# A change to a kernel

A Trainium2 kernel in Tile for eight cores. Each change is traced through the code before it is run; then its result is given, and at the end why.

## The inputs

From the reference program:

~~~python
D_MODEL = 1024
BATCH = 1
SEQ = 256
DEPTH = 2
HEAD_DIM = 64
N_HEADS_A = 4
N_HEADS_B = 6
N_HEADS_C = 6
WIDTH_A = N_HEADS_A * HEAD_DIM
WIDTH_B = N_HEADS_B * HEAD_DIM
WIDTH_C = N_HEADS_C * HEAD_DIM
MIX_WIDTH = WIDTH_A + WIDTH_B + WIDTH_C
DIFF_DIM = HEAD_DIM // 2
ROPE_THETA = 500000.0
ROPE_FRACTION = 4
Q_BLOCK = 128
DILATED_CONFIGS = ((128, 1), (512, 4), (2048, 16))
SW_BLOCK = 64
GRID_W = 64
NA_ROWS_MAX = 8
NA_COLS = 16
D_FF_DENSE = 2816
N_EXPERTS = 8
TOP_K = 2
D_FF_EXPERT = 3584
N_DENSE = (DEPTH + 1) // 2
N_MOE = DEPTH // 2
DEEPNORM_ALPHA = (2 * DEPTH) ** 0.25
DEEPNORM_BETA = (8 * DEPTH) ** -0.25
LN_EPS = 1e-5
NEG = -1e30
kernel_name = 'hybrid_diff_dilated_natten_moe_encoder'
_drawn_inputs = setup_float32
def setup_float32(seed: int = 0) -> dict:
    key = jax.random.key(0)
    ks = jax.random.split(key, 18)
    D = D_MODEL
    f32 = jnp.float32
    def nrm(k, shape, scale):
        return jax.random.normal(k, shape, f32) * scale
    col_scale = np.ones(3 * MIX_WIDTH, np.float32)
    off = 0
    for w in (WIDTH_A, WIDTH_B, WIDTH_C):
        col_scale[off + 2 * w: off + 3 * w] = DEEPNORM_BETA
        off += 3 * w
    return {
        'x': nrm(ks[0], (BATCH, SEQ, D), 1.0),
        'w_in': nrm(ks[1], (DEPTH, D, 3 * MIX_WIDTH), D ** -0.5) * jnp.asarray(col_scale),
        'w_out': nrm(ks[2], (DEPTH, MIX_WIDTH, D), MIX_WIDTH ** -0.5 * DEEPNORM_BETA),
        'beta_mix': 1.0 + nrm(ks[3], (DEPTH, MIX_WIDTH), 0.02),
        'diff_lambda': nrm(ks[4], (DEPTH, 4, DIFF_DIM), 0.1),
        'diff_norm_g': 1.0 + nrm(ks[5], (DEPTH, HEAD_DIM), 0.02),
        'na_rpb': nrm(ks[6], (DEPTH, N_HEADS_C, 2 * NA_ROWS_MAX - 1, 2 * NA_COLS - 1), 0.02),
        'ln1_g': 1.0 + nrm(ks[7], (DEPTH, D), 0.02),
        'ln1_b': nrm(ks[8], (DEPTH, D), 0.02),
        'ln2_g': 1.0 + nrm(ks[9], (DEPTH, D), 0.02),
        'ln2_b': nrm(ks[10], (DEPTH, D), 0.02),
        'ffn_w_gate': nrm(ks[11], (N_DENSE, D, D_FF_DENSE), D ** -0.5),
        'ffn_w_up': nrm(ks[12], (N_DENSE, D, D_FF_DENSE), D ** -0.5),
        'ffn_w_down': nrm(ks[13], (N_DENSE, D_FF_DENSE, D), D_FF_DENSE ** -0.5 * DEEPNORM_BETA),
        'moe_w_router': nrm(ks[14], (N_MOE, D, N_EXPERTS), D ** -0.5),
        'moe_w_gate': nrm(ks[15], (N_MOE, N_EXPERTS, D, D_FF_EXPERT), D ** -0.5),
        'moe_w_up': nrm(ks[16], (N_MOE, N_EXPERTS, D, D_FF_EXPERT), D ** -0.5),
        'moe_w_down': nrm(ks[17], (N_MOE, N_EXPERTS, D_FF_EXPERT, D), D_FF_EXPERT ** -0.5 * DEEPNORM_BETA),
    }
def setup_float32(seed=0):
    import zlib
    import numpy as np
    out = dict(_drawn_inputs(seed))
    spreads = {}
    factors = {'beta_mix': 7.239, 'diff_lambda': 3.895, 'diff_norm_g': 8.0, 'na_rpb': 64.0}
    for name, (base, spread) in spreads.items():
        noise = np.random.default_rng([zlib.crc32(name.encode()), seed]).standard_normal(out[name].shape)
        drawn = base * np.exp(spread * noise) if base else spread * noise
        out[name] = __import__('jax').numpy.asarray(drawn.astype(out[name].dtype))
    for name, factor in factors.items():
        out[name] = (out[name] * factor).astype(out[name].dtype)
    return out
def setup_inputs():
    return {k: jnp.asarray(v).astype(jnp.bfloat16) for k, v in setup_float32(0).items()}
~~~

## The kernel

This version passes the check below. Parts that the changes do not touch are left out, as marked.

~~~python
import math
import numpy as np
import ml_dtypes
import concourse.bass as bass
from concourse import mybir
BF = mybir.dt.bfloat16
F32 = mybir.dt.float32
I32 = mybir.dt.int32
ALU = mybir.AluOpType
AF = mybir.ActivationFunctionType
AX = mybir.AxisListType
ALL = [list(range(8))]
NEG = -1e30
ALPHA = 4 ** 0.25
EPS = 1e-5
GUW = 10752
NMIN = 48
S8 = ("core_a", "core_b", "hbm")
def input_shard_spec():
    return {
        "w_out": (None, S8, None),
        "beta_mix": (None, S8),
        "ffn_w_gate": (None, None, S8),
        "ffn_w_up": (None, None, S8),
        "ffn_w_down": (None, S8, None),
        "moe_w_gate": (None, None, None, S8),
        "moe_w_up": (None, None, None, S8),
        "moe_w_down": (None, None, S8, None),
    }
def _bf(a):
    return np.ascontiguousarray(np.asarray(a, np.float32).astype(ml_dtypes.bfloat16))
def _kind(core):
    return "A" if core < 2 else ("B" if core < 5 else "C")
def _log_table():
    logs = np.log(np.array([1.0, 2.0, 3.0]))
    best = None
    for c in np.linspace(-2, 2, 8001):
        v = (logs + c).astype(np.float32)
        q = v.astype(ml_dtypes.bfloat16).astype(np.float32)
        d = q - v
        err = d.max() - d.min()
        if best is None or err < best[0]:
            best = (err, q)
    return best[1]
# ... lines 45 to 48 left out
    bias = np.zeros((8, 128, 2, 256), np.float32)
# ... lines 50 to 76 left out
        sc = 32 ** -0.5 if kd == "A" else 0.125
# ... lines 78 to 97 left out
    def bits(a):
        return np.ascontiguousarray(a.reshape(8, 128, -1).astype(np.float32)).view(np.uint16)
    tab = np.concatenate([_bf(perm).view(np.uint16), _bf(bias).reshape(8, 128, 512).view(np.uint16), bits(flags), bits(rope)], 2)
    return np.ascontiguousarray(tab).view(np.float32)
def kernel(tc, ins, outs):
    nc = tc.nc
    out = outs[0]
    V, A, G, T = nc.vector, nc.scalar, nc.gpsimd, nc.tensor
# ... lines 106 to 123 left out
    with contextlib.ExitStack() as es:
        cp = es.enter_context(tc.sbuf_pool(name="const", bufs=1))
        sm = es.enter_context(tc.sbuf_pool(name="small", bufs=2))
        mw = es.enter_context(tc.sbuf_pool(name="moew", bufs=1))
        mg = es.enter_context(tc.sbuf_pool(name="moeg", bufs=6))
        pm = es.enter_context(tc.psum_pool(name="pm", bufs=4))
# ... lines 130 to 132 left out
        sp = early.enter_context(tc.sbuf_pool(name="work", bufs=1))
        def after(dma, marker):
            if marker is not None:
                tc.add_manual_dep(dma.ins, marker.ins.name, mybir.DependencyInfo(
                    mybir.DependencyClass.Sync, mybir.DependencyReason.DATA), reason="prefetch")
        def bcast(outt, int_, **kw):
            with tc.collective(replica_groups=ALL, shared_outs=[outt], sems=1) as cc:
                (recv,) = cc.sems
                inc = cc.remote_dma_broadcast_einops(outt, int_, remote_sem=recv, **kw)
                cc.wait_inc(recv, inc, acquire=[outt])
        SPD = nc.sync.dma_start
        pid = nc.sync.partition_id()
# ... lines 145 to 149 left out
        E = [mg.tile([128, GUW], BF, name=f"E{i}", tag="mg") for i in range(2)]
# ... lines 151 to 155 left out
        def load_win(l, j):
            return SPD(wins[l][:, j], ins["w_in"][l].rearrange("(k p) f -> p k f", p=128)[:, :, bass.ds(qoff + j * st, 128)])
        x = ins["x"]
        pidV = nc.vector.partition_id()
        AD = nc.scalar.dma_start
        tiny = cp.tile([128, 1], F32, name="tiny")
        V.memset(tiny[:], 0.0)
        def table(fn, marker=None):
            t_ = sm.tile([128, 1], F32, name="tt")
            a_ = A.activation(t_[:], tiny[:], fn)
            after(a_, marker)
            return a_
        tb0 = table(AF.Exp)
        cb = cp.tile([128, 320], BF, name="cb")
        ident, jrev = cb[:, 0:128], cb[:, 128:256]
        selt = cb[:, 256:320].rearrange("p (c m) -> p c m", c=2)
        xtok = sp.tile([128, 2, 1024], BF, name="xtok", tag="rcv")
# ... lines 173 to 176 left out
        tabf = sp.tile([128, 848], F32, name="tab")
# ... lines 178 to 185 left out
        rpb = [sp.tile([128, 2, 2, 256], BF, name=f"rg{l}") for l in range(2)]
        pidA = nc.scalar.partition_id()
        cheadA = (pidA - 5) * ((pidA + 3) // 8) * 2
        def load_rpb(l, hs, dma=SPD, ch=chead, cs=(0, 1), bs=(0, 1)):
            for h in hs:
                for c in cs:
                    for b in bs:
                        src = bass.AP(rt[0].tensor, (ch + h) * 465 + l * 6 * 465 + (6 - 2 * c + b) * 31 - 48, [[1, 64], [31, 4], [1, 64]])
                        d_ = dma(rpb[l][64 * b:64 * b + 64, h, c, :].rearrange("p (r k) -> p r k", r=4), src)
                        if dma is AD:
                            after(d_, tb0)
            return d_
# ... lines 198 to 200 left out
        dl = cp.tile([128, 2, 128], BF, name="dl")
        AD(dl[:], ins["diff_lambda"].rearrange("l a d -> l (a d)").partition_broadcast(128))
        bet = cp.tile([128, 2], BF, name="bet")
        AD(bet[:], ins["beta_mix"].rearrange("l p -> p l"))
        gn = cp.tile([128, 2], BF, name="gn")
# ... lines 206 to 209 left out
        xres_b = sp.tile([128, 256], BF, name="xres_b")
# ... lines 211 to 213 left out
        selqt = cp.tile([4, 128], BF, name="selqt")
        SPD(selqt[:], d_selq[:, :])
        lnp = sp.tile([4, 4, 2, 256], BF, name="lnp", tag="xa")
        for i, nm in enumerate(("ln1_g", "ln1_b", "ln2_g", "ln2_b")):
            SPD(lnp[:, i], ins[nm].rearrange("l (q f) -> q l f", q=4))
        cf = cp.tile([128, 776], F32, name="cf")
        SPD(cf[:], d_cf[:, :])
        identf, onesb, iota, onesf = cf[:, 0:128], cf[:, 128:256], cf[:, 256:768], cf[:, 768:776]
# ... lines 222 to 224 left out
        def q_(cost, fn):
            pending.append((cost, fn))
        def issue(budget, marker):
            while pending and pending[0][0] <= budget:
                cost, fn = pending.pop(0)
                budget -= cost
                after(fn(), marker)
        def issue_upto(n, marker):
            while pending and not (len(wgus) == n and pending[0][0] == 1.39 and len(pending) % 6 == 0):
                cost, fn = pending.pop(0)
                after(fn(), marker)
        wr = cp.tile([128, 8, 8], BF, name="wr")
        mb = cp.tile([128, 512], BF, name="mb")
        g2b = cp.tile([128, 2, 128], BF, name="g2b")
        upper, ones_b = mb[:, 0:128], mb[:, 128:256]
        aI = mb[:, 256:512].rearrange("p (i m) -> p i m", i=2)
        wdp = mw.tile([128, 4, 1024], BF, name="wdp")
        wgus = []
        def ld_gu(e, nm, o, h):
            if o == 0 and h == 0:
                w = mg.tile([128, GUW], BF, name="wgu", tag="mg")
                wgus.append(w)
            ks = slice(4 * h, 4 * h + 4)
            wv = wgus[e][:, 0:7680].rearrange("p (k f) -> p k f", k=8)
            d_ = SPD(wv[:, ks, o:o + 448], ins[nm][0, e].rearrange("(k p) f -> p k f", p=128)[:, ks])
            if o and h:
                merges.append((e, lambda wv=wv: G.tensor_copy(wv[:, :, 448:512], wv[:, :, 896:960])))
            return d_
        def ld_dn(e, a, n):
            return SPD(wgus[e][:, 7680:10752].rearrange("p (k f) -> p k f", k=3)[:, a:a + n], ins["moe_w_down"][0, e, a * 128:(a + n) * 128, :].rearrange("(k p) f -> p k f", p=128))
        merges = []
        def merge_upto(e, marker):
            while merges and merges[0][0] <= e:
                after(merges.pop(0)[1](), marker)
# ... lines 259 to 278 left out
        zero = cp.tile([128, 128], BF, name="zero")
        zmov = cp.tile([128, 512], BF, name="zmov")
        V.memset(zero[:], 0.0)
        V.memset(zmov[:], 0.0)
        marks = {}
        def warm(n, marker):
            pool_, tg_ = (pm, "m") if marks.get("pb_closed") else (pb, "big")
            wt_ = pool_.tile([128, 512], F32, name="warm", tag=tg_)
            for _ in range(n):
                after(T.matmul(wt_[:], zero[:], zmov[:], start=True, stop=True), marker)
        issue(5.3, None)
        warm(6, None)
        xT = sp.tile([128, 8, 256], BF, name="xT", tag="xc")
        for half in range(2):
            tp = pm.tile([128, 4, 256], BF, name="tp0", tag="m")
            for c in range(2):
                for k in range(4):
                    T.transpose(tp[:, k, c * 128:(c + 1) * 128], xtok[:, c, (half * 4 + k) * 128:(half * 4 + k + 1) * 128], ident)
            V.tensor_copy(xT[:, half * 4:half * 4 + 4, :], tp[:])
        nlam, fvec = [], []
        def make_lam(l):
            li = 0.8 - 0.6 * math.exp(-0.3 * l)
            pr = sm.tile([128, 2, 32], F32, name="pr")
            d4 = dl[:, l, :].rearrange("p (a b d) -> p a b d", a=2, b=2)
            V.tensor_tensor(pr[:], d4[:, :, 0, :], d4[:, :, 1, :], op=ALU.mult)
            ss = sm.tile([128, 2], F32, name="ss")
            V.tensor_reduce(ss[:], pr[:], axis=AX.X, op=ALU.add)
            ee = sm.tile([128, 2], F32, name="ee")
            A.activation(ee[:], ss[:], AF.Exp)
            df = sm.tile([128, 1], F32, name="df")
            V.scalar_tensor_tensor(df[:], ee[:, 1:2], -li, ee[:, 0:1], op0=ALU.add, op1=ALU.subtract)
            nl = cp.tile([128, 1], F32, name=f"nlam{l}")
            V.tensor_tensor(nl[:], df[:], flg[:, 0:1], op=ALU.mult)
            nlam.append(nl)
            t0 = sm.tile([128, 1], F32, name="t0")
            V.tensor_scalar(t0[:], gn[:, l:l + 1], 1.0 - li, -1.0, op0=ALU.mult, op1=ALU.add)
            V.tensor_scalar(t0[:], t0[:], flg[:, 0:1], 1.0, op0=ALU.mult, op1=ALU.add)
            fv = cp.tile([128, 1], F32, name=f"fv{l}")
            V.tensor_tensor(fv[:], t0[:], bet[:, l:l + 1], op=ALU.mult)
            fvec.append(fv)
        lnb = sp.tile([128, 4, 2, 256], BF, name="lnb")
        def make_lnb(mk):
            for i in range(4):
                ps = pm.tile([128, 512], F32, name="ps", tag="m")
                after(T.matmul(ps[:], selqt[:], lnp[:, i].rearrange("p a f -> p (a f)"), start=True, stop=True), mk)
                A.copy(lnb[:, i].rearrange("p a f -> p (a f)"), ps[:])
        mhalf = cp.tile([128, 1], F32, name="mhalf")
        V.memset(mhalf[:], -0.5)
        make_lam(0)
        make_lam(1)
        jrevC = sp.tile([128, 128], BF, name="jrevC")
        V.tensor_scalar(jrevC[:], jrev, flg[:, 2:3], None, op0=ALU.mult)
        def attention(l, mov, stat):
# ... lines 332 to 335 left out
            for i in (1, 0):
                ps = pm.tile([128, 256], F32, name="qk%d" % i, tag="m")
                for k in range(8):
                    mk = T.matmul(ps[:], w[:, i, k, :], mov(k), start=(k == 0), stop=(k == 7))
                    if i == 1 and k == 0:
                        first = mk
                qk.append(ps)
            v_ps = pm.tile([128, 2, 128], F32, name="v_ps", tag="m")
            for j, i in enumerate((1, 0)):
                bf = sp.tile([128, 256], BF, name="qkb%d" % i, tag="qkb%d" % i)
                A.copy(bf[:], qk[j][:])
                t1 = sp.tile([128, 256], F32, name="t1", tag="t1%d" % i)
                V.tensor_tensor(t1[:], qk[j][:], rope[:, 0, :], op=ALU.mult)
                rp = pm.tile([128, 256], F32, name="rp", tag="m")
                T.matmul(rp[:], perm, bf[:], start=True, stop=True)
                t2 = sp.tile([128, 256], F32, name="t2", tag="t2%d" % i)
                V.tensor_tensor(t2[:], rp[:], rope[:, 1, :], op=ALU.mult)
                r = sp.tile([128, 256], BF, name="qkr%d" % i, tag="qkr%d" % i)
                V.tensor_tensor(r[:], t1[:], t2[:], op=ALU.add)
                qkr.append(r)
            kr, qr = qkr
            for c in range(2):
                for k in range(8):
                    T.matmul(v_ps[:, c, :], stat(k, c), w[:, 2, k, :], start=(k == 0), stop=(k == 7))
            v_sb = sp.tile([128, 2, 128], BF, name="v_sb", tag="v_sb")
            qm = sp.tile([128, 2, 2, 256], BF, name="qm", tag="qm")
            for m in range(2):
                V.tensor_scalar(qm[:, 0, m, :], qr[:], flg[:, 3 + m:4 + m], None, op0=ALU.mult)
            for m in range(2):
                A.activation(qm[:, 1, m, :], qr[:], AF.Copy, scale=flg[:, 5 + m:6 + m])
            A.copy(v_sb[:], v_ps[:])
            p_sb = [sp.tile([128, 2, 2, 256], BF, name="p_sb%d" % h, tag="p_sb%d" % h) for h in range(2)]
            sums = [sm.tile([128, 2, 2], F32, name="sums%d" % h) for h in range(2)]
            rs = sm.tile([128, 2, 2], F32, name="rs")
            coef = sm.tile([128, 2, 2], F32, name="coef")
            nmx = [[sm.tile([128, 2], F32, name="nmx%d%d" % (h, m)) for m in range(2)] for h in range(2)]
            s0c = [sm.tile([128, 2], F32, name="s0c%d" % h) for h in range(2)]
            pc = sp.tile([128, 2, 2, 256], BF, name="pc", tag="pc")
            pT = sp.tile([128, 2, 2, 256], BF, name="pT", tag="pT")
            ssq = [sm.tile([128, 2], F32, name="ssq%d" % h) for h in range(2)]
            bas = sm.tile([128, 2, 2], F32, name="bas")
            fac = [sm.tile([128, 2], F32, name="fac%d" % h) for h in range(2)]
            osq = sp.tile([128, 2, 64], F32, name="osq", tag="osq")
            on = sp.tile([128, 2, 2, 64], BF, name="on", tag="on")
            ms_ = tc.manual_schedule(engines={mybir.EngineType.DVE, mybir.EngineType.Activation})
            ms_.__enter__()
            for h in range(2):
                for m in range(2):
                    s_ps = pb.tile([128, 2, 256], F32, name="s_ps", tag="big")
                    for c in range(2):
                        T.matmul(s_ps[:, c, :], jrev, cbias[:, c, :], start=True, stop=False)
                        T.matmul(s_ps[:, c, :], jrevC[:], rpb[l][:, h, c, :], start=False, stop=False)
                        s_last = T.matmul(s_ps[:, c, :], qm[:, h, m, c * 128:(c + 1) * 128], kr[:], start=False, stop=True)
                    V.tensor_reduce(nmx[h][m][:], s_ps[:], axis=AX.X, op=ALU.max, negate=True)
                    for c in range(2):
                        exp_i = A.activation(p_sb[h][:, m, c, :], s_ps[:, c, :], AF.Exp, bias=nmx[h][m][:, c:c + 1], accum_out=sums[h][:, m, c:c + 1])
            o_l = []
            def scale_o(h):
                V.tensor_tensor(on[:, :, h, :], o_l[h][:], fac[h][:].rearrange("p (c o) -> p c o", o=1).to_broadcast([128, 2, 64]), op=ALU.mult)
            pts = [None, None]
            def mix(h):
                V.reciprocal(rs[:, h], sums[h][:, 1])
                V.scalar_tensor_tensor(coef[:, h], sums[h][:, 0], nlam[l][:], rs[:, h], op0=ALU.mult, op1=ALU.mult)
                pts[h] = pm.tile([128, 2, 256], BF, name="pt_ps", tag="m")
                for c in range(2):
                    V.scalar_tensor_tensor(pc[:, h, c, :], p_sb[h][:, 1, c, :], coef[:, h, c:c + 1], p_sb[h][:, 0, c, :], op0=ALU.mult, op1=ALU.add)
                    for kc in range(2):
                        T.transpose(pts[h][:, kc, c * 128:(c + 1) * 128], pc[:, h, c, kc * 128:(kc + 1) * 128], ident)
            def weigh(h):
                V.tensor_copy(pT[:, h], pts[h][:])
                o_ps = pm.tile([128, 2, 64], F32, name="o_ps", tag="m")
                o_l.append(o_ps)
                for c in range(2):
                    for kc in range(2):
                        mko = T.matmul(o_ps[:, c, :], pT[:, h, kc, c * 128:(c + 1) * 128], v_sb[:, kc, 64 * h:64 * h + 64], start=(kc == 0), stop=(kc == 1))
                for c in range(2):
                    A.activation(osq[:, c, :], o_ps[:, c, :], AF.Square, accum_out=ssq[h][:, c:c + 1])
                return mko
            def norm(h):
                V.scalar_tensor_tensor(bas[:, h], ssq[h][:], flg[:, 8:9], s0c[h][:], op0=ALU.mult, op1=ALU.add)
                G.tensor_tensor(fac[h][:], bas[:, h], mhalf[:].to_broadcast([128, 2]), op=ALU.pow)
            def den2(h):
                V.scalar_tensor_tensor(s0c[h][:], sums[h][:, 0], flg[:, 1:2], sums[h][:, 0], op0=ALU.mult, op1=ALU.mult)
            warm(4, s_last)
            mix(0)
            den2(0)
            mk0 = weigh(0)
            warm(2, mk0)
            mix(1)
            den2(1)
            norm(0)
            mk1 = weigh(1)
            scale_o(0)
            warm(6, mk1)
            norm(1)
            scale_o(1)
            ot_ps = pm.tile([128, 256], BF, name="ot_ps", tag="m")
            for c in range(2):
                T.transpose(ot_ps[:, c * 128:(c + 1) * 128], on[:, c].rearrange("p h d -> p (h d)"), ident)
            oT = sp.tile([128, 256], BF, name="oT", tag="oT")
            V.tensor_scalar(oT[:], ot_ps[:], fvec[l][:], None, op0=ALU.mult)
            ms_.__exit__(None, None, None)
            return first, lambda c, hf, ps: T.matmul(ps, oT[:, c::2], w_out[:, hf * 512:(hf + 1) * 512], start=True, stop=True)
        def rs_ln(proj, xres, gi, nm, npre, pool=None):
            src = sp.tile([128, 2, 1024], BF, name="src", tag="src")
            for hf in range(2):
                for c in range(2):
                    ps = pm.tile([128, 512], F32, name="part", tag="m")
                    proj(c, hf, ps[:])
                    mk = (V.tensor_copy if c == 0 else A.copy)(src[:, c, hf * 512:(hf + 1) * 512], ps[:])
            issue(npre, mk)
            warm(6 if nm != "a" else 2, mk)
            if nm == "a":
                make_lnb(mk)
            if nm == "c":
                router_bias(mk)
            rcv = sp.tile([128, 2, 1024], BF, name="rcv" + nm, tag="rcv")
            bcast(rcv[:], src[:], rearrange="R (S t) c f -> S (R t) c f")
            stp = pm.tile([128, 2], F32, name="stp", tag="m")
            T.matmul(stp[:], onesb, flg[:, 11:13], start=True, stop=False)
            y = pm.tile([128, 256], F32, name="y", tag="m")
            for q in range(4):
                for c in range(2):
                    mky = T.matmul(y[32 * q:32 * q + 32, :], selt[:, c, :], rcv[:, c, 256 * q:256 * q + 256], start=(c == 0), stop=(c == 1))
            marks["src"] = mk
            warm(2, mky)
            z = sp.tile([128, 256], F32, name="z", tag="z")
            st2 = sm.tile([128, 2], F32, name="st2")
            V.scalar_tensor_tensor(z[:], xres[:], ALPHA, y[:], op0=ALU.mult, op1=ALU.add, accum_out=st2[:, 0:1])
            junk = sp.tile([128, 256], F32, name="junk", tag="zg")
            A.activation(junk[:], z[:], AF.Square, accum_out=st2[:, 1:2])
            T.matmul(stp[:], onesb, st2[:], start=False, stop=True)
            var = sm.tile([128, 1], F32, name="var")
            mean = sm.tile([128, 2], F32, name="mean")
            mk = V.tensor_copy(mean[:], stp[:])
            if nm != "c":
                warm(3, mk)
            V.scalar_tensor_tensor(var[:], mean[:, 0:1], mean[:, 0:1], mean[:, 1:2], op0=ALU.mult, op1=ALU.subtract, reverse1=True)
            rstd = sm.tile([128, 1], F32, name="rstd" + nm)
            G.tensor_tensor(rstd[:], var[:], mhalf[:], op=ALU.pow)
            g_, b_ = lnb[:, 2 * (gi % 2), gi // 2, :], lnb[:, 2 * (gi % 2) + 1, gi // 2, :]
            zg = sp.tile([128, 256], F32, name="zg", tag="zg")
            V.scalar_tensor_tensor(zg[:], z[:], mean[:, 0:1], g_, op0=ALU.subtract, op1=ALU.mult)
            xb = (pool or sp).tile([128, 256], BF, name="xb", tag="xb")
            V.scalar_tensor_tensor(xb[:], zg[:], rstd[:], b_, op0=ALU.mult, op1=ALU.add)
            def residual():
                xn = (pool or sp).tile([128, 256], F32, name="xn" + nm, tag="xn" + nm)
                V.scalar_tensor_tensor(xn[:], zg[:], rstd[:], b_, op0=ALU.mult, op1=ALU.add)
                return xn
            if nm == "c":
                return xb, zg, rstd
            return xb, residual
        wrf = cp.tile([128, 8, 8], F32, name="wrf")
        lgb = cp.tile([32, 8], F32, name="lgb")
        def router_bias(mk):
            after(G.tensor_copy(wrf[:], wr[:]), mk)
            bt_ps = pm.tile([128, 2, 128], BF, name="bt_ps", tag="m")
            for j in range(2):
                after(T.transpose(bt_ps[:, j, :], lnb[:, 1, 1, j * 128:(j + 1) * 128], ident), mk)
            bT = sp.tile([128, 2, 128], BF, name="bT", tag="junk2")
            A.copy(bT[:], bt_ps[:])
            lb = pm.tile([32, 8], F32, name="lb", tag="m")
            for k in range(8):
                q, j = k // 2, k % 2
                T.matmul(lb[:], bT[:, j, 32 * q:32 * q + 32], wr[:, k, :], start=(k == 0), stop=(k == 7))
            A.copy(lgb[:], lb[:])
        def gather_T(xb, nm, need_stat, npre):
            tp = pm.tile([128, 2, 128], BF, name="tp", tag="m")
            for j in range(2):
                T.transpose(tp[:, j, :], xb[:, j * 128:(j + 1) * 128], ident)
            xs = sp.tile([128, 256], BF, name="xs", tag="xs")
            mk = V.tensor_copy(xs[:].rearrange("p (q j t) -> p j q t", q=4, j=2), tp[:].rearrange("p j (q t) -> p j q t", q=4))
            issue(npre, mk)
            warm(7, mk)
            xa = sp.tile([128, 8, 256], BF, name="xa" + nm, tag="xa")
            bcast(xa[:], xs[:], repeat="R p f -> S p R f")
            mov = lambda k: xa[:, :, k * 32:(k + 1) * 32]
            if not need_stat:
                return mov, None
            xc = sp.tile([128, 8, 256], BF, name="xc" + nm, tag="xc")
            xav = xa[:].rearrange("p r (k t) -> p k r t", k=8)
            for i in range(4):
                (A.copy if i == 3 else V.tensor_copy)(xc[:, 2 * i:2 * i + 2, :].rearrange("p k (r t) -> p k r t", r=8), xav[:, 2 * i:2 * i + 2])
            stat = lambda k, c: xc[:, k, c * 128:(c + 1) * 128]
            return mov, stat
        _, proj = attention(0, lambda k: xT[:, k, :], lambda k, c: xT[:, k, c * 128:(c + 1) * 128])
        xres0 = sp.tile([128, 256], F32, name="xres0", tag="xres0")
        G.tensor_copy(xres0[:], xres_b[:])
        xb, res = rs_ln(proj, xres0, 0, "a", 4.5)
        mov, _ = gather_T(xb, "a", False, 11.4)
        xn = res()
        hF = sp.tile([128, 3, 256], BF, name="hF")
        for fc in range(3):
            n = 128 if fc < 2 else 96
            hp = pm.tile([128, 2, 256], F32, name="hp", tag="m")
            for i, wt in enumerate((wgF, wuF)):
                for k in range(8):
                    T.matmul(hp[0:n, i, :], wt[:, k, fc * 128:fc * 128 + n], mov(k), start=(k == 0), stop=(k == 7))
            th = sp.tile([128, 256], F32, name="th", tag=("z", "th1")[fc % 2])
            lastsilu = A.activation(th[0:n, :], hp[0:n, 0, :], AF.Silu)
            V.tensor_tensor(hF[0:n, fc, :], th[0:n, :], hp[0:n, 1, :], op=ALU.mult)
        table(AF.Exp, lastsilu)
        def proj_ffn(c, hf, ps):
            for fc in range(3):
                n = 128 if fc < 2 else 96
                T.matmul(ps, hF[0:n, fc, c::2], wdF[0:n, fc, hf * 512:(hf + 1) * 512], start=(fc == 0), stop=(fc == 2))
        xb, res = rs_ln(proj_ffn, xn, 1, "b", 5.0)
        mov, stat = gather_T(xb, "b", True, 18.5)
        xn = res()
        _, proj = attention(1, mov, stat)
        xb, zgc, rstdc = rs_ln(proj, xn, 2, "c", 4.0, mw)
        tf_ps = pm.tile([128, 2, 128], F32, name="tf_ps", tag="m")
        for j in range(2):
            T.transpose(tf_ps[:, j, :], zgc[:, j * 128:(j + 1) * 128], identf)
        xnT = mw.tile([128, 2, 128], F32, name="xnT")
        mk = A.copy(xnT[:], tf_ps[:])
        xt1 = mw.tile([128, 2, 1024], BF, name="xt1")
        with tc.collective(replica_groups=ALL, shared_outs=[xt1[:]], sems=1) as cc:
            (recv,) = cc.sems
            inc = 0
            for q in range(4):
                inc += cc.remote_dma_broadcast_einops(xt1[:, :, 256 * q:256 * q + 256], xb[32 * q:32 * q + 32, :], remote_sem=recv, repeat="R (t c) f -> S (R t) c f", sizes={"c": 2})
            cc.wait_inc(recv, inc, acquire=[xt1[:]])
        early.close()
        pbs.close()
        marks["pb_closed"] = True
        pg = es.enter_context(tc.psum_pool(name="pg", bufs=1))
        sp = es.enter_context(tc.sbuf_pool(name="moe", bufs=1))
        lg = pm.tile([32, 8], F32, name="lg", tag="m")
# ... lines 565 to 567 left out
        lgs = sm.tile([32, 8], F32, name="lgs")
        mk = V.scalar_tensor_tensor(lgs[:], lg[:], rstdc[0:32, :], lgb[:], op0=ALU.mult, op1=ALU.add)
        GU = []
        for i in range(4):
            t = pg.tile([128, 2, 256], F32, name=f"gu{i}")
            z_i = T.matmul(t[:].rearrange("p a f -> p (a f)"), zero[:], mb[:], start=True, stop=True)
            after(z_i, mk)
            GU.append(t)
        warm(3, mk)
        cl = cp.tile([128, 2, 8], F32, name="cl")
        bcast(cl[:], lgs[:], repeat="R (t c) f -> S (R t) c f", sizes={"c": 2})
        m8 = sm.tile([128, 2, 8], F32, name="m8")
        M = sm.tile([128, 2, 8], BF, name="M")
        for c in range(2):
            V.max(m8[:, c, :], cl[:, c, :])
        for c in range(2):
            mk = V.tensor_scalar(M[:, c, :], cl[:, c, :], m8[:, c, 1:2], None, op0=ALU.is_ge)
        issue_upto(6, mk)
        Mc = sm.tile([128, 8], F32, name="Mc")
        V.tensor_tensor(Mc[:], M[:, 0, :], M[:, 1, :], op=ALU.add)
        Eb = sm.tile([128, 16], BF, name="Eb")
        V.memset(Eb[:], 0.0)
        V.tensor_tensor_scan(Eb[:, 1:9], onesf[:, 0:8], Mc[:], 0.0, op0=ALU.mult, op1=ALU.add)
        pos = pm.tile([128, 2, 8], F32, name="pos", tag="m")
        cnt = pm.tile([128, 16], F32, name="cnt", tag="m")
        T.matmul(cnt[:, 0:9], ones_b, Eb[:, 0:9], start=True, stop=True)
        T.matmul(pos[:].rearrange("p c e -> p (c e)"), upper, M[:].rearrange("p c e -> p (c e)"), start=True, stop=False)
        T.matmul(pos[:, 0, :], ones_b, Eb[:, 0:8], start=False, stop=False)
        T.matmul(pos[:, 1, :], ones_b, Eb[:, 0:8], start=False, stop=False)
        T.matmul(pos[:, 1, :], ones_b, M[:, 0, :], start=False, stop=True)
        pm1 = sm.tile([128, 2, 8], F32, name="pm1")
        mkp = V.scalar_tensor_tensor(pm1[:], pos[:], 1.0, M[:], op0=ALU.add, op1=ALU.mult)
        warm(6, mkp)
        ph = sm.tile([128, 2], F32, name="ph")
        V.tensor_reduce(ph[:], pm1[:], axis=AX.X, op=ALU.max)
        pl = sm.tile([128, 2], F32, name="pl")
        V.tensor_reduce(pl[:], pm1[:], axis=AX.X, op=ALU.add)
        V.tensor_tensor(pl[:], pl[:], ph[:], op=ALU.subtract)
        P = sp.tile([128, 2, 512], BF, name="P", tag="obP")
        P2 = sp.tile([128, 2, 512], BF, name="P2")
        for sh in range(2):
            hs = slice(sh * 256, sh * 256 + 256)
            for c in range(2):
                V.tensor_scalar(P2[:, c, hs], iota[:, hs], pl[:, c:c + 1], None, op0=ALU.is_equal)
                marks["P%d" % sh] = V.scalar_tensor_tensor(P[:, c, hs], iota[:, hs], ph[:, c:c + 1], P2[:, c, hs], op0=ALU.is_equal, op1=ALU.add)
        cs = sm.tile([1, 16], F32, name="cs")
        after(V.tensor_copy(cs[:, 0:9], cnt[0:1, 0:9]), marks["P0"])
        ci = sp.tile([1, 16], I32, name="ci")
        V.tensor_scalar(ci[:, 0:8], cs[:, 0:8], 0.0, 512.0, op0=ALU.max, op1=ALU.min)
        V.tensor_tensor(cs[:, 0:8], cs[:, 1:9], cs[:, 0:8], op=ALU.subtract)
        V.tensor_scalar(ci[:, 8:16], cs[:, 0:8], float(NMIN), 256.0, op0=ALU.max, op1=ALU.min)
        xgp = sp.tile([128, 8, 768], BF, name="xgp", tag="xgp")
        after(G.memset(xgp[:, :, 512:768], 0.0), mkp)
        for sh in range(2):
            for kp in range(4):
                gp = pm.tile([128, 2, 256], F32, name="gp", tag="m")
                for kk in range(2):
                    k = 2 * kp + kk
                    for c in range(2):
                        T.matmul(gp[:, kk, :], xt1[:, c, k * 128:(k + 1) * 128], P[:, c, sh * 256:sh * 256 + 256], start=(c == 0), stop=(c == 1))
                xg_last = (V.tensor_copy if kp % 2 == 0 else A.copy)(xgp[:, 2 * kp:2 * kp + 2, sh * 256:sh * 256 + 256], gp[:])
        merge_upto(4, mkp)
        nm1 = sm.tile([128, 2], F32, name="nm1")
        after(V.tensor_scalar(nm1[:], m8[:, :, 0], -1.0, None, op0=ALU.mult), marks["P1"])
        ca = sm.tile([128, 2, 8], F32, name="ca")
        for c in range(2):
            ex_i = A.activation(ca[:, c, :], cl[:, c, :], AF.Exp, bias=nm1[:, c:c + 1])
        table(AF.Silu, ex_i)
        V.tensor_tensor(ca[:], ca[:], M[:], op=ALU.mult)
        gh = sm.tile([128, 2], F32, name="gh")
        den = sm.tile([128, 2], F32, name="den")
        gj = sm.tile([128, 8], F32, name="gj")
        for c in range(2):
            V.scalar_tensor_tensor(gj[:], pm1[:, c, :], ph[:, c:c + 1], ca[:, c, :], op0=ALU.is_equal, op1=ALU.mult, accum_out=gh[:, c:c + 1])
        V.tensor_reduce(den[:], ca[:], axis=AX.X, op=ALU.add)
        V.reciprocal(den[:], den[:])
        V.tensor_tensor(gh[:], gh[:], den[:], op=ALU.mult)
        ghb = sp.tile([128, 2, 2], BF, name="ghb")
        V.tensor_copy(ghb[:, :, 0], gh[:])
        V.tensor_scalar(ghb[:, :, 1], gh[:], -2.0, 1.0, op0=ALU.mult, op1=ALU.add)
        PGT = sp.tile([128, 4, 2, 128], BF, name="PGT")
        gs = sp.tile([128, 4], F32, name="gs")
        xt1v = xt1[:, :, bass.ds(pidV * 128, 128)]
        xr = cp.tile([128, 2, 128], F32, name="xr")
        after(V.tensor_scalar(xr[:], xt1v, ALPHA, None, op0=ALU.mult), xg_last)
        def regs(ap, eng, lo, hi):
            return nc.values_load_multi_w_load_instructions(
                ap, engines=[eng], min_val=lo, max_val=hi,
                skip_runtime_bounds_check_because="clamped to this range on the vector engine")[1]
        ET = mybir.EngineType
        nP = regs(ci[0:1, 8:16], ET.PE, 1, 256)
        oA = regs(ci[0:1, 0:8], ET.Activation, 0, 512)
        oV = regs(ci[0:1, 0:8], ET.DVE, 0, 512)
        oG = regs(ci[0:1, 0:8], ET.Pool, 0, 512)
        ypk = sp.tile([128, 8, 768], BF, name="ypk")
        h_all = [sp.tile([128, 4, 256], BF, name=f"h{i}") for i in range(2)]
        for i in range(2):
            after(G.memset(h_all[i][64 - 64 * i:128 - 64 * i, 3, :], 0.0), mkp)
        xgc = []
        yp_last = [None]
        def gate_up(e):
            merge_upto(e, None)
            w = wgus[e]
            if e == 0:
                xg = xgp
            else:
                xg = sp.tile([128, 8, 256], BF, name="xgs", tag="xgs%d" % (e % 3))
                if e <= 2:
                    V.tensor_copy(xg[:], xgp[:, :, bass.ds(oV[e], 256)])
                else:
                    xgc.append(G.tensor_copy(xg[:], xgp[:, :, bass.ds(oG[e], 256)]))
            r = nc.tensor.shape_register(e)
            nc.tensor.move_shape([r], [[(1, nP[e])]])
            h = h_all[e % 2]
            lo = slice(0, 64) if e % 2 == 0 else slice(64, 128)
            for pr in range(2):
                gt, us = GU[2 * pr], GU[2 * pr + 1]
                if pr == 0:
                    parts = ((gt, 0, 0), (gt, 1, 128), (us, 0, 512), (us, 1, 640))
                else:
                    parts = ((gt, 1, 384), (gt, 0, 256), (us, 0, 768))
                for t, j, s0 in parts:
                    for k in range(8):
                        T.matmul(t[:, j, :].shape_from_register(r), w[:, k * 960 + s0:k * 960 + s0 + 128], xg[:, k, 0:256].shape_from_register(r), start=(k == 0), stop=(k == 7))
                sg = sp.tile([128, 2, 256], F32, name="sg", tag="sg%d" % pr)
                if pr == 0:
                    A.activation(sg[:], gt[:, 0:2, :], AF.Silu)
                    V.tensor_tensor(h[:, 0:2, :], sg[:], us[:], op=ALU.mult)
                else:
                    A.activation(sg[64:128, 1, :], gt[0:64, 1, :], AF.Silu)
                    A.activation(sg[:, 0, :], gt[:, 0, :], AF.Silu)
                    V.tensor_tensor(h[lo, 3, :], sg[64:128, 1, :], gt[64:128, 1, :], op=ALU.mult)
                    V.tensor_tensor(h[:, 2, :], sg[:, 0, :], us[:, 0, :], op=ALU.mult)
            return r
        def down(e, r):
            w = wgus[e]
            h = h_all[e % 2]
            for hf in range(2):
                for d2 in range(2):
                    yp = Y[2 * hf + d2]
                    for dd in range(2):
                        d = hf * 4 + 2 * d2 + dd
                        for fc in range(4):
                            lw = w[:, 7680 + fc * 1024 + d * 128:7680 + fc * 1024 + (d + 1) * 128] if fc < 3 else wdp[:, e // 2, d * 128:(d + 1) * 128]
                            yp_last[0] = T.matmul(yp[:, dd, :].shape_from_register(r), lw, h[:, fc, :].shape_from_register(r), start=(fc == 0), stop=(fc == 3))
                    o = oA[e] if hf == 0 else oV[e]
                    (A.copy if hf == 0 else V.tensor_copy)(ypk[:, 4 * hf + 2 * d2:4 * hf + 2 * d2 + 2, bass.ds(o, 256)], yp[:])
        Y = []
        pgt_ps = pm.tile([128, 4, 2, 128], BF, name="pgt_ps", tag="m")
        gs_ps = pm.tile([128, 4], F32, name="gs_ps", tag="m")
        for sc in range(4):
            ss_ = slice(sc * 128, sc * 128 + 128)
            for c in range(2):
                T.transpose(pgt_ps[:, sc, c, :], P[:, c, ss_], ident)
            for c in range(2):
                T.matmul(gs_ps[:, sc:sc + 1], P[:, c, ss_], ghb[:, c, 0:1], start=(c == 0), stop=False)
                T.matmul(gs_ps[:, sc:sc + 1], P2[:, c, ss_], ghb[:, c, 1:2], start=False, stop=(c == 1))
        A.copy(PGT[:], pgt_ps[:])
        A.copy(gs[:], gs_ps[:])
        for i in range(4):
            t = pm.tile([128, 2, 256], F32, name="yacc", tag="m")
            T.matmul(t[:].rearrange("p a f -> p (a f)"), zero[:], mb[:], start=True, stop=True)
            Y.append(t)
        prev = None
        for e in range(8):
            r = gate_up(e)
            if prev is not None:
                down(*prev)
            prev = (e, r)
            if e >= 1:
                issue_upto(min(e + 6, 8), None)
                merge_upto(e + 1, None)
        down(*prev)
        rya = [sp.tile([128, 8, 256], BF, name=f"rya{i}", tag=("xgs0", "xgs1")[i]) for i in range(2)]
        with tc.collective(replica_groups=ALL, shared_outs=[rya[0][:], rya[1][:]], sems=2) as cc:
            incs = [cc.remote_dma_broadcast_einops(rya[i][:], ypk[:, :, 256 * i:256 * i + 256], remote_sem=cc.sems[i], rearrange="R p S f -> S p R f") for i in range(2)]
            for i in range(2):
                cc.wait_inc(cc.sems[i], incs[i], acquire=[rya[i][:]])
        warm(10, yp_last[0])
        ys = sp.tile([128, 4, 128], BF, name="ys")
        for i in range(2):
            acc = pm.tile([128, 2, 128], F32, name="acc", tag="m")
            for j in range(2):
                for R in range(8):
                    T.matmul(acc[:, j, :], rya[i][:, R, j * 128:(j + 1) * 128], ident, start=(R == 0), stop=(R == 7))
            for j in range(2):
                if j == 0:
                    V.tensor_scalar(ys[:, 2 * i + j, :], acc[:, j, :], gs[:, 2 * i + j:2 * i + j + 1], None, op0=ALU.mult)
                else:
                    A.activation(ys[:, 2 * i + j, :], acc[:, j, :], AF.Copy, scale=gs[:, 2 * i + j:2 * i + j + 1])
        f_ps = [pm.tile([128, 128], F32, name="f_ps", tag="m") for _ in range(2)]
        zf = sp.tile([128, 2, 128], F32, name="zf")
        zq = sp.tile([128, 2, 128], F32, name="zq")
        stf = sp.tile([128, 2, 2], F32, name="stf")
        for c in range(2):
            for sc in range(4):
                T.matmul(f_ps[c][:], PGT[:, sc, c, :], ys[:, sc, :], start=(sc == 0), stop=(sc == 3))
            V.scalar_tensor_tensor(zf[:, c, :], xr[:, c, :], 1.0, f_ps[c][:], op0=ALU.mult, op1=ALU.add, accum_out=stf[:, 0, c:c + 1])
            A.activation(zq[:, c, :], zf[:, c, :], AF.Square, accum_out=stf[:, 1, c:c + 1])
        sta = sp.tile([128, 8, 4], F32, name="sta")
        bcast(sta[:], stf[:].rearrange("p a c -> p (a c)"), repeat="R p f -> S p R f")
        sts = sp.tile([128, 4], F32, name="sts")
        V.tensor_reduce(sts[:], sta[:].rearrange("p r f -> p f r"), axis=AX.X, op=ALU.add)
        V.tensor_scalar(sts[:], sts[:], 1.0 / 1024, None, op0=ALU.mult)
        m2 = sp.tile([128, 2], F32, name="m2")
        V.tensor_tensor(m2[:], sts[:, 0:2], sts[:, 0:2], op=ALU.mult)
        V.scalar_tensor_tensor(m2[:], sts[:, 2:4], EPS, m2[:], op0=ALU.add, op1=ALU.subtract)
        rstd = sp.tile([128, 2], F32, name="frstd")
        G.tensor_tensor(rstd[:], m2[:], mhalf[:].to_broadcast([128, 2]), op=ALU.pow)
        fs = sp.tile([128, 2, 128], BF, name="fs")
        for c in range(2):
            V.scalar_tensor_tensor(zq[:, c, :], zf[:, c, :], sts[:, c:c + 1], g2b[:, 0, :], op0=ALU.subtract, op1=ALU.mult)
        for c in range(2):
            V.scalar_tensor_tensor(fs[:, c, :], zq[:, c, :], rstd[:, c:c + 1], g2b[:, 1, :], op0=ALU.mult, op1=ALU.add)
        fa = sp.tile([128, 2, 8, 128], BF, name="fa", tag="xgs2")
        with tc.collective(replica_groups=ALL, shared_outs=[fa[:, 0], fa[:, 1]], sems=2) as cc:
            incs = [cc.remote_dma_broadcast_einops(fa[:, c], fs[:, c], remote_sem=cc.sems[c], repeat="R p f -> S p R f") for c in range(2)]
            for c in range(2):
                cc.wait_inc(cc.sems[c], incs[c], acquire=[fa[:, c]])
        ot = out[0].rearrange("(n c) d -> n c d", c=2)
        for c in range(2):
            SPD(ot[:, c, :], fa[:, c].rearrange("p r f -> p (r f)"))
~~~

## The check

Each version is built for the chip and then run in the instruction-level simulator with its race detector on. The run must end, and the outputs must be finite and agree with the reference within bounds. A version can fail by a data race, a semaphore race, a deadlock, NaN or inf, wrong values, a read of memory that it has not written, or a refusal by the build. The simulator fills memory that was never written with NaN and refuses most reads of bytes that still belong to an earlier tile. Tile gives a tile its slot at its first write; tiles of one tag take their slots in the order in which the code first writes them, while other ready work may be reordered; a deadlock over slots is found when the kernel is built. The race detector takes semaphore waits and drains, with what follows from them, as order. Queue order serves between TensorE's matmuls and transposes, except in the row-tile case below; on another engine it does not order a compute instruction's write after an earlier compute instruction's read, whatever the distance. It also counts as data races, when nothing orders them, two engines on one PSUM bank and 32-partition quadrant, reads included; two matmuls from different row tiles of one tiling mode into one bank and quadrant; and two Pool instructions in which different Q7 cores both read or both write the same 16 partitions, the cores being counted from each operand's start partition. A wait on an engine's compute instruction covers its earlier compute instructions. Most reads of SBUF or PSUM bytes last written under another tensor's name are refused, padding included.

## Change 1, to the kernel above

~~~diff
--- before.py
+++ after.py
@@ -444,11 +444,12 @@
                     proj(c, hf, ps[:])
                     mk = (V.tensor_copy if c == 0 else A.copy)(src[:, c, hf * 512:(hf + 1) * 512], ps[:])
             issue(npre, mk)
-            warm(6 if nm != "a" else 2, mk)
+            if nm == "c":
+                router_bias(mk)
+            else:
+                warm(6 if nm != "a" else 2, mk)
             if nm == "a":
                 make_lnb(mk)
-            if nm == "c":
-                router_bias(mk)
             rcv = sp.tile([128, 2, 1024], BF, name="rcv" + nm, tag="rcv")
             bcast(rcv[:], src[:], rearrange="R (S t) c f -> S (R t) c f")
             stp = pm.tile([128, 2], F32, name="stp", tag="m")
@@ -494,11 +495,13 @@
                 after(T.transpose(bt_ps[:, j, :], lnb[:, 1, 1, j * 128:(j + 1) * 128], ident), mk)
             bT = sp.tile([128, 2, 128], BF, name="bT", tag="junk2")
             A.copy(bT[:], bt_ps[:])
+            warm(3, mk)
             lb = pm.tile([32, 8], F32, name="lb", tag="m")
             for k in range(8):
                 q, j = k // 2, k % 2
                 T.matmul(lb[:], bT[:, j, 32 * q:32 * q + 32], wr[:, k, :], start=(k == 0), stop=(k == 7))
             A.copy(lgb[:], lb[:])
+            warm(2, mk)
         def gather_T(xb, nm, need_stat, npre):
             tp = pm.tile([128, 2, 128], BF, name="tp", tag="m")
             for j in range(2):
@@ -587,7 +590,13 @@
         V.tensor_tensor(Mc[:], M[:, 0, :], M[:, 1, :], op=ALU.add)
         Eb = sm.tile([128, 16], BF, name="Eb")
         V.memset(Eb[:], 0.0)
-        V.tensor_tensor_scan(Eb[:, 1:9], onesf[:, 0:8], Mc[:], 0.0, op0=ALU.mult, op1=ALU.add)
+        eb_i = V.tensor_tensor_scan(Eb[:, 1:9], onesf[:, 0:8], Mc[:], 0.0, op0=ALU.mult, op1=ALU.add)
+        nm1 = sm.tile([128, 2], F32, name="nm1")
+        after(V.tensor_scalar(nm1[:], m8[:, :, 0], -1.0, None, op0=ALU.mult), eb_i)
+        ca = sm.tile([128, 2, 8], F32, name="ca")
+        for c in range(2):
+            ex_i = A.activation(ca[:, c, :], cl[:, c, :], AF.Exp, bias=nm1[:, c:c + 1])
+        table(AF.Silu, ex_i)
         pos = pm.tile([128, 2, 8], F32, name="pos", tag="m")
         cnt = pm.tile([128, 16], F32, name="cnt", tag="m")
         T.matmul(cnt[:, 0:9], ones_b, Eb[:, 0:9], start=True, stop=True)
@@ -618,22 +627,19 @@
         V.tensor_scalar(ci[:, 8:16], cs[:, 0:8], float(NMIN), 256.0, op0=ALU.max, op1=ALU.min)
         xgp = sp.tile([128, 8, 768], BF, name="xgp", tag="xgp")
         after(G.memset(xgp[:, :, 512:768], 0.0), mkp)
-        for sh in range(2):
-            for kp in range(4):
-                gp = pm.tile([128, 2, 256], F32, name="gp", tag="m")
+        Y = [pm.tile([128, 2, 256], F32, name="yacc", tag="m") for _ in range(4)]
+        def gather(sh, kps):
+            for kp in kps:
+                gp = Y[kp]
                 for kk in range(2):
                     k = 2 * kp + kk
                     for c in range(2):
                         T.matmul(gp[:, kk, :], xt1[:, c, k * 128:(k + 1) * 128], P[:, c, sh * 256:sh * 256 + 256], start=(c == 0), stop=(c == 1))
-                xg_last = (V.tensor_copy if kp % 2 == 0 else A.copy)(xgp[:, 2 * kp:2 * kp + 2, sh * 256:sh * 256 + 256], gp[:])
+                marks["xg"] = (V.tensor_copy if kp % 2 == 0 else A.copy)(xgp[:, 2 * kp:2 * kp + 2, sh * 256:sh * 256 + 256], gp[:])
+        gather(0, range(4))
+        gather(1, range(2))
         merge_upto(4, mkp)
-        nm1 = sm.tile([128, 2], F32, name="nm1")
-        after(V.tensor_scalar(nm1[:], m8[:, :, 0], -1.0, None, op0=ALU.mult), marks["P1"])
-        ca = sm.tile([128, 2, 8], F32, name="ca")
-        for c in range(2):
-            ex_i = A.activation(ca[:, c, :], cl[:, c, :], AF.Exp, bias=nm1[:, c:c + 1])
-        table(AF.Silu, ex_i)
-        V.tensor_tensor(ca[:], ca[:], M[:], op=ALU.mult)
+        after(V.tensor_tensor(ca[:], ca[:], M[:], op=ALU.mult), marks["P1"])
         gh = sm.tile([128, 2], F32, name="gh")
         den = sm.tile([128, 2], F32, name="den")
         gj = sm.tile([128, 8], F32, name="gj")
@@ -649,7 +655,7 @@
         gs = sp.tile([128, 4], F32, name="gs")
         xt1v = xt1[:, :, bass.ds(pidV * 128, 128)]
         xr = cp.tile([128, 2, 128], F32, name="xr")
-        after(V.tensor_scalar(xr[:], xt1v, ALPHA, None, op0=ALU.mult), xg_last)
+        after(V.tensor_scalar(xr[:], xt1v, ALPHA, None, op0=ALU.mult), marks["P1"])
         def regs(ap, eng, lo, hi):
             return nc.values_load_multi_w_load_instructions(
                 ap, engines=[eng], min_val=lo, max_val=hi,
@@ -712,7 +718,26 @@
                             yp_last[0] = T.matmul(yp[:, dd, :].shape_from_register(r), lw, h[:, fc, :].shape_from_register(r), start=(fc == 0), stop=(fc == 3))
                     o = oA[e] if hf == 0 else oV[e]
                     (A.copy if hf == 0 else V.tensor_copy)(ypk[:, 4 * hf + 2 * d2:4 * hf + 2 * d2 + 2, bass.ds(o, 256)], yp[:])
-        Y = []
+        prev = None
+        for e in range(8):
+            r = gate_up(e)
+            if e == 0:
+                gather(1, range(2, 4))
+            if prev is not None:
+                down(*prev)
+            prev = (e, r)
+            if e == 0:
+                down(*prev)
+                prev = None
+            if e >= 1:
+                issue_upto(min(e + 6, 8), None)
+                merge_upto(e + 1, None)
+        down(*prev)
+        rya = [sp.tile([128, 8, 256], BF, name=f"rya{i}", tag=("xgs0", "xgs1")[i]) for i in range(2)]
+        with tc.collective(replica_groups=ALL, shared_outs=[rya[0][:], rya[1][:]], sems=2) as cc:
+            incs = [cc.remote_dma_broadcast_einops(rya[i][:], ypk[:, :, 256 * i:256 * i + 256], remote_sem=cc.sems[i], rearrange="R p S f -> S p R f") for i in range(2)]
+            for i in range(2):
+                cc.wait_inc(cc.sems[i], incs[i], acquire=[rya[i][:]])
         pgt_ps = pm.tile([128, 4, 2, 128], BF, name="pgt_ps", tag="m")
         gs_ps = pm.tile([128, 4], F32, name="gs_ps", tag="m")
         for sc in range(4):
@@ -724,26 +749,7 @@
                 T.matmul(gs_ps[:, sc:sc + 1], P2[:, c, ss_], ghb[:, c, 1:2], start=False, stop=(c == 1))
         A.copy(PGT[:], pgt_ps[:])
         A.copy(gs[:], gs_ps[:])
-        for i in range(4):
-            t = pm.tile([128, 2, 256], F32, name="yacc", tag="m")
-            T.matmul(t[:].rearrange("p a f -> p (a f)"), zero[:], mb[:], start=True, stop=True)
-            Y.append(t)
-        prev = None
-        for e in range(8):
-            r = gate_up(e)
-            if prev is not None:
-                down(*prev)
-            prev = (e, r)
-            if e >= 1:
-                issue_upto(min(e + 6, 8), None)
-                merge_upto(e + 1, None)
-        down(*prev)
-        rya = [sp.tile([128, 8, 256], BF, name=f"rya{i}", tag=("xgs0", "xgs1")[i]) for i in range(2)]
-        with tc.collective(replica_groups=ALL, shared_outs=[rya[0][:], rya[1][:]], sems=2) as cc:
-            incs = [cc.remote_dma_broadcast_einops(rya[i][:], ypk[:, :, 256 * i:256 * i + 256], remote_sem=cc.sems[i], rearrange="R p S f -> S p R f") for i in range(2)]
-            for i in range(2):
-                cc.wait_inc(cc.sems[i], incs[i], acquire=[rya[i][:]])
-        warm(10, yp_last[0])
+        warm(6, yp_last[0])
         ys = sp.tile([128, 4, 128], BF, name="ys")
         for i in range(2):
             acc = pm.tile([128, 2, 128], F32, name="acc", tag="m")
~~~

### Trace

1. Hunks in the diff's order.
- `rs_ln`: for `nm == "c"`, `router_bias(mk)` replaces `warm(6, mk)`. The "a" and "b" paths keep their warm counts.
- `router_bias`: adds `warm(3, mk)` and `warm(2, mk)`, with pool `pb`, tag "big".
- Router: `nm1`, `ca`, the two Exp activations and `table(AF.Silu, ex_i)` move up behind `eb_i`.
- Gather: the `gp` tiles (pm, tag "m") become four tiles `Y`. Gather is split into `gather(0, range(4))`, `gather(1, range(2))` and later `gather(1, range(2, 4))`.
- `ca *= M` and `xr` now wait on `marks["P1"]`.
- The expert loop and the `rya` collective move ahead of `pgt_ps`/`gs_ps`. `down(0)` runs inside trip 0. The zeroing matmuls on `yacc` go. The last warm drops from 10 to 6.

2. Do the new warms disturb router_bias? `warm` picks `pb` while `marks["pb_closed"]` is unset, and that is set only after `pbs.close()`, later than the "c" call. So no tag "m" slot is taken between `bt_ps` and `lb`. The warm writes a whole [128,512] F32 tile that nobody reads. Its inputs `zero` and `zmov` are memset early. `bt_ps` is copied by `A.copy(bT[:], bt_ps[:])` as before, and `mk` is a copy already traced. Earlier users of "big" are the `s_ps` tiles, whose readers (reduce and Exp) precede the projection that yields `mk`. The size of `pb` is left out, but one never-read tile at a time is enough here.

3. Are the moved softmax pieces written before use? `m8` is filled by the two `V.max` calls, `cl` by the broadcast. `nm1` reads `m8[:, :, 0]` and waits on `eb_i`, an earlier VectorE instruction, so there is no cycle. The Exp activations write both halves of `ca`. `V.tensor_tensor(ca, ca, M)` is traced later, after `marks["P1"]`, which the `sh == 1` loop sets last. The Silu table load follows `ex_i`, and no Exp comes later in the program. The tiles are F32 [128,2] and [128,2,8] in `sm`, used once each under their tags; `tt` has two slots and no reader.

4. Slots of tag "m" (bufs=4), run by hand. Before `Y` the last tiles are `lg`, `pos`, `cnt`, and the `warm(6, mkp)` tile, in `pm` now. `lg` ends at `lgs`; `pos` at `pm1`; `cnt` at the copy to `cs`, which waits on `marks["P0"]`; warm has no reader. None of these readers depends on `Y`, so the four slots free up and `gather(0, 0..3)` takes them at its first writes. From there to `down(7)` all four slots are held. Does anything inside need a fifth?
 `gate_up` uses `GU` from `pg`; `down` uses `Y`; `issue_upto` and `merge_upto` use SBUF; no warm stands in the loop. The next "m" tiles are `pgt_ps` and `gs_ps`, now traced after `down(*prev)`. Had they stayed in their old place after the `Y` writes, they would have waited for a slot until `down(7)`; the move takes them out. Afterwards `pgt_ps`, `gs_ps`, warm, `acc`, `acc`, `f_ps` ×2 rotate, each with readers that precede the reuse. No slot cycle.

5. PSUM contents without the zeroing matmul. `down` writes only nP[e] columns (48 to 256), yet `yp[:]` copies 2×256. Is the tail ever unwritten? `gather(0, ...)` writes `gp[:, kk, :]` for kk 0 and 1, 128 partitions by 256 columns, hence the full 2 KiB of each bank under the same tile. The Trainium skill's PSUM page says that a first matmul clears written bits and not data, so the kk=1 start leaves kk=0's finished sums intact, and likewise dd=1 leaves dd=0 in `down`. The tail is therefore finite token data rather than zero.

6. Can that non-zero tail reach the result? Expert e writes `ypk` at offset o[e], width 256. Take counts 64 each: e=0 covers 0..255, its good part 0..63; e=1 at 64 overwrites 64..319; the middle trip e=4 overwrites 256..511; e=7 starts at 448 with good part to 511, and its tail falls at 512..703. The broadcast reads `ypk` 0:512 only. Two choices per token give 2×256=512 slots, so every sent column is some expert's good part. With e=7's count at 20, columns 20..47 read the zeroed xgp and still fall past 512. For this overwrite the copy order by e matters: down(0), then down(1) in trip 2, … down(6) in trip 7, then down(7). It is still ascending, with hf=0 always on ScalarE and hf=1 always on VectorE.

7. The loop's new shape. e=0: `gate_up(0)`, `gather(1, 2..3)`, prev is None, `down(0)`, prev None. e=1: `gate_up(1)`, no down, prev=(1,r). e=2: `gate_up(2)`, `down(1)`. e=7: `gate_up(7)`, `down(6)`; then `down(7)`. Every expert is done once, with its own shape register.
 `h_all[0]` is read by `down(0)` before `gate_up(2)` rewrites it. `wgus`: six slots, 0..5 loaded by `issue_upto(6)`; trip 1 asks for wgu 6 after `down(0)` is traced, trip 2 for wgu 7 after `down(1)`. The dependencies run forward.

8. Does expert 0 or 1 read `xgp` too early? `gate_up(0)` reads `xgp[:, k, 0:256]`, all written by `gather(0)`. `gate_up(1)` reads `bass.ds(oV[1], 256)`, anywhere in 0..767; columns 256:512 for k=4..7 come from `gather(1, range(2, 4))`, traced in trip 0 ahead of it, and 512:768 from the memset. So the read follows all writers in trace order. The late gather writes columns 256:512, disjoint from what expert 0 reads.

9. Bank conflicts on `Y`. Sequence for Y[2]: matmul (sh 0), VectorE copy, matmul (sh 1) after `gate_up(0)`, VectorE copy, `down(0)` matmuls, VectorE copy. Y[1]: ScalarE copies throughout. Each alternation is one tensor in one bank, the case Tile orders by its access history. All matmuls there use 128 rows, so no differing row tiles meet.

10. Moved tail. `P`, `P2` and `ghb` live in bufs=1 tiles whose tags have no later printed user, so `pgt_ps` transposes and `gs_ps` sums read them intact. `PGT` and `gs` are written before `ys` and `f_ps` read them. `xr` reads `xt1`, acquired long before, so waiting on `marks["P1"]` loses no data dependency. `marks["xg"]` is unused and harmless. `rya` still takes "xgs0" and "xgs1" after the last `xg` users.

11. Forecast: no fault found on any traced path. The riskiest new access is `yp[:]` copied from banks no longer zeroed; it is closed by `gather(0, range(4))` writing all 512 columns of every `Y`, with wrong tails overwritten or landing beyond column 512. A pass is expected.

Verdict before the run: it passes the check (chance of passing: 90 in 100).

### Result

The version passed the check.

## Why change 1 passed

A near version read memory that it had not written, or went out of bounds:

~~~text
concourse.bass_interp.WorkerFailure: Worker process crashed during simulation: 1 (exit code 1), 2 (exit code 1), 3 (exit code 1), 4 (exit code 1), 5 (exit code 1), 6 (exit code 1), 7 (exit code 1), 8 (exit code 1)
Worker 1 raised RuntimeError: Attempt to read data for psum tensor yacc_1343 (id: 100) accessed memory that's potentially conflicting with
- pgt_ps_1313 (line 722, id: 96)
(The other workers' errors are in this exception's `raised`, and on stderr.)
~~~

From that version to this one (the hunks that bear on the fault; one other is left out):

~~~diff
--- before.py
+++ after.py
@@ -628,12 +628,15 @@
         xgp = sp.tile([128, 8, 768], BF, name="xgp", tag="xgp")
         after(G.memset(xgp[:, :, 512:768], 0.0), mkp)
-        for sh in range(2):
-            for kp in range(4):
-                gp = pm.tile([128, 2, 256], F32, name="gp", tag="m")
+        Y = [pm.tile([128, 2, 256], F32, name="yacc", tag="m") for _ in range(4)]
+        def gather(sh, kps):
+            for kp in kps:
+                gp = Y[kp]
                 for kk in range(2):
                     k = 2 * kp + kk
                     for c in range(2):
                         T.matmul(gp[:, kk, :], xt1[:, c, k * 128:(k + 1) * 128], P[:, c, sh * 256:sh * 256 + 256], start=(c == 0), stop=(c == 1))
-                xg_last = (V.tensor_copy if kp % 2 == 0 else A.copy)(xgp[:, 2 * kp:2 * kp + 2, sh * 256:sh * 256 + 256], gp[:])
+                marks["xg"] = (V.tensor_copy if kp % 2 == 0 else A.copy)(xgp[:, 2 * kp:2 * kp + 2, sh * 256:sh * 256 + 256], gp[:])
+        gather(0, range(4))
+        gather(1, range(2))
         merge_upto(4, mkp)
         after(V.tensor_tensor(ca[:], ca[:], M[:], op=ALU.mult), marks["P1"])
@@ -720,16 +723,5 @@
             r = gate_up(e)
             if e == 0:
-                pgt_ps = pm.tile([128, 4, 2, 128], BF, name="pgt_ps", tag="m")
-                gs_ps = pm.tile([128, 4], F32, name="gs_ps", tag="m")
-                for sc in range(4):
-                    ss_ = slice(sc * 128, sc * 128 + 128)
-                    for c in range(2):
-                        T.transpose(pgt_ps[:, sc, c, :], P[:, c, ss_], ident)
-                    for c in range(2):
-                        T.matmul(gs_ps[:, sc:sc + 1], P[:, c, ss_], ghb[:, c, 0:1], start=(c == 0), stop=False)
-                        T.matmul(gs_ps[:, sc:sc + 1], P2[:, c, ss_], ghb[:, c, 1:2], start=False, stop=(c == 1))
-                A.copy(PGT[:], pgt_ps[:])
-                A.copy(gs[:], gs_ps[:])
-                Y = [pm.tile([128, 2, 256], F32, name="yacc", tag="m") for _ in range(4)]
+                gather(1, range(2, 4))
             if prev is not None:
                 down(*prev)
@@ -747,5 +739,16 @@
             for i in range(2):
                 cc.wait_inc(cc.sems[i], incs[i], acquire=[rya[i][:]])
-        warm(10, yp_last[0])
+        pgt_ps = pm.tile([128, 4, 2, 128], BF, name="pgt_ps", tag="m")
+        gs_ps = pm.tile([128, 4], F32, name="gs_ps", tag="m")
+        for sc in range(4):
+            ss_ = slice(sc * 128, sc * 128 + 128)
+            for c in range(2):
+                T.transpose(pgt_ps[:, sc, c, :], P[:, c, ss_], ident)
+            for c in range(2):
+                T.matmul(gs_ps[:, sc:sc + 1], P[:, c, ss_], ghb[:, c, 0:1], start=(c == 0), stop=False)
+                T.matmul(gs_ps[:, sc:sc + 1], P2[:, c, ss_], ghb[:, c, 1:2], start=False, stop=(c == 1))
+        A.copy(PGT[:], pgt_ps[:])
+        A.copy(gs[:], gs_ps[:])
+        warm(6, yp_last[0])
         ys = sp.tile([128, 4, 128], BF, name="ys")
         for i in range(2):
~~~

The easiest place to break is `down`, which copies whole `yp[:]` tiles of 512 columns while its matmuls write only `nP[e]` columns (48 to 256) of each half. With the zeroing matmul on `yacc` removed, the rest of each bank must have been written under the same tile's name. `gather(0, range(4))` does that: `gp = Y[kp]`, and for `kk` 0 and 1 it writes 256 columns on 128 partitions, all of the 2 KiB bank, before any `down`.

The near version allocated `Y` inside trip 0, straight after `pgt_ps` and `gs_ps` of the same tag "m", and its gather used separate `gp` tiles. The short matmuls were then the first writes to `yacc`, and the full-width copy met bytes still under another name: "yacc_1343 ... potentially conflicting with - pgt_ps_1313". The rule comes from the check and the message: most reads of bytes last written under another tensor's name are refused.

The stale tails are finite: gathered tokens, or an earlier expert's products where that expert's width was larger. Later experts overwrite them, in ascending order per engine, or they fall past column 511 of `ypk`, and the broadcast sends 0 to 511. `pgt_ps` and `gs_ps` now come after `down(*prev)`, when the four slots can be released.

The trace in hindsight. The forecast was right. Step 5 decided it, and step 6 closed the values. Its "48 to 256" columns are right: the clamp `float(NMIN), 256.0` sets the run value, and `ET.PE, 1, 256` is only the declared bound. Its "finite token data" holds for expert 0 only; for a later expert the tail can also hold an earlier, wider expert's products, which are finite too, so the conclusion stands. Step 4 is false in its list of tiles before `Y`: `warm(3, mk)` after `GU` also takes a tag "m" slot, so the last four are that tile, `cnt`, `pos` and the `warm(6, mkp)` tile. That tile has no reader, so the four slots still free up. Step 9 holds: `xt1`, `P`, `lw` and `h` all span 128 partitions. Step 2 rested on the left-out size of `pb`, and it did not name the earlier `warm` tiles that also use tag "big"; they have no readers. The pass settles the doubts over slots, tails and late gather in the simulator; the chip is not run.

To carry over. When a zeroing write of a PSUM tile is removed and later matmuls have a register-set width, check that some earlier instruction writes every byte the full-width copy reads, under that same tile's name.
